# A change to a kernel

A Trainium2 kernel in raw Bass. Each change is traced through the code before it is run; then its result is given, and at the end why.

## The inputs

From the reference program:

~~~python
D_MODEL = 1024
BATCH = 1
SEQ = 256
DEPTH = 2
DEC_BATCH = 1
DEC_SEQ = 1024
PAST_LEN = 512
GRID_W = 64
MLA_HEADS = 4
QK_NOPE = 128
QK_ROPE = 64
V_HEAD = 128
Q_RANK = 256
KV_RANK = 128
MLA_WIDTH = MLA_HEADS * V_HEAD
CONV_GROUPS = 4
CONV_WIDTH = 256
CONV_K = 3
CMLP_GROUPS = 4
CMLP_WIDTH = 256
CHUNK = 128
MIX_WIDTH = MLA_WIDTH + CONV_WIDTH + CMLP_WIDTH
IN_WIDTH = Q_RANK + KV_RANK + QK_ROPE + 3 * CONV_WIDTH + 2 * CMLP_WIDTH
N_EXPERTS = 16
EC_FACTOR = 2
EXPERT_FF = D_MODEL // 2
ROPE_BASE = 10000.0
EPS = 1e-6
Q_BLOCK = 128
kernel_name = "hybrid_mla_conv_gmlp_ec_diffusion_step"
_drawn_inputs = setup_inputs
def setup_inputs(seed: int = 0) -> dict:
    key = jax.random.key(seed)
    ks = jax.random.split(key, 26)
    f32 = jnp.float32
    def nrm(k, shape, scale):
        return jax.random.normal(k, shape, f32) * scale
    return {
        "x_prompt": nrm(ks[0], (BATCH, SEQ, D_MODEL), 1.0),
        "x_sample": nrm(ks[1], (DEC_BATCH, DEC_SEQ, D_MODEL), 1.0),
        "cache_ckv": nrm(ks[2], (DEC_BATCH, DEPTH, PAST_LEN, KV_RANK), 1.0),
        "cache_krope": nrm(ks[3], (DEC_BATCH, DEPTH, PAST_LEN, QK_ROPE), 1.0),
        "c": nrm(ks[4], (DEC_BATCH, D_MODEL), 1.0),
        "c_ctx": nrm(ks[5], (D_MODEL,), 1.0),
        "w_ada": nrm(ks[6], (DEPTH, D_MODEL, 6 * D_MODEL), 0.5 * D_MODEL ** -0.5),
        "b_ada": nrm(ks[7], (DEPTH, 6 * D_MODEL), 0.02),
        "norm1_g": 1.0 + nrm(ks[8], (DEPTH, D_MODEL), 0.05),
        "norm2_g": 1.0 + nrm(ks[9], (DEPTH, D_MODEL), 0.05),
        "w_in": nrm(ks[10], (DEPTH, D_MODEL, IN_WIDTH), D_MODEL ** -0.5),
        "q_norm_g": 1.0 + nrm(ks[11], (DEPTH, Q_RANK), 0.05),
        "kv_norm_g": 1.0 + nrm(ks[12], (DEPTH, KV_RANK), 0.05),
        "w_uq": nrm(ks[13], (DEPTH, Q_RANK, MLA_HEADS * (QK_NOPE + QK_ROPE)), Q_RANK ** -0.5),
        "w_ukv": nrm(ks[14], (DEPTH, KV_RANK, MLA_HEADS * (QK_NOPE + V_HEAD)), KV_RANK ** -0.5),
        "conv_w": nrm(ks[15], (DEPTH, CONV_K, CONV_WIDTH), CONV_K ** -0.5),
        "spatial_w": nrm(ks[16], (DEPTH, CMLP_GROUPS, CHUNK, CHUNK), CHUNK ** -0.5),
        "spatial_b": 1.0 + nrm(ks[17], (DEPTH, CMLP_GROUPS, CHUNK), 0.1),
        "w_out": nrm(ks[18], (DEPTH, MIX_WIDTH, D_MODEL), MIX_WIDTH ** -0.5),
        "w_router": nrm(ks[19], (DEPTH, D_MODEL, N_EXPERTS), D_MODEL ** -0.5),
        "w_gate": nrm(ks[20], (DEPTH, N_EXPERTS, D_MODEL, EXPERT_FF), D_MODEL ** -0.5),
        "w_up": nrm(ks[21], (DEPTH, N_EXPERTS, D_MODEL, EXPERT_FF), D_MODEL ** -0.5),
        "w_down": nrm(ks[22], (DEPTH, N_EXPERTS, EXPERT_FF, D_MODEL), EXPERT_FF ** -0.5),
        "final_norm_g": 1.0 + nrm(ks[23], (D_MODEL,), 0.05),
    }
def setup_inputs(seed=0):
    import zlib
    import numpy as np
    out = dict(_drawn_inputs(seed))
    spreads = {}
    factors = {'cache_ckv': 7.129, 'cache_krope': 8.0, 'norm2_g': 3.54, 'q_norm_g': 8.0}
    for name, (base, spread) in spreads.items():
        noise = np.random.default_rng([zlib.crc32(name.encode()), seed]).standard_normal(out[name].shape)
        drawn = base * np.exp(spread * noise) if base else spread * noise
        out[name] = __import__('jax').numpy.asarray(drawn.astype(out[name].dtype))
    for name, factor in factors.items():
        out[name] = (out[name] * factor).astype(out[name].dtype)
    return out
~~~

## The kernel

This version passes the check below. Parts that the changes do not touch are left out, as marked.

~~~python
from contextlib import ExitStack
import numpy as np
import concourse.bass as bass
from concourse import mybir
F32 = mybir.dt.float32
U32 = mybir.dt.uint32
ALU = mybir.AluOpType
ACT = mybir.ActivationFunctionType
AX = mybir.AxisListType.X
P = 128
DEPTH, D = 2, 1024
NP, NS, PAST = 256, 1024, 512
T = NP + NS
NT = T // P
PT = NP // P
KD = D // P
HEADS, NOPE, ROPE, VH = 4, 128, 64, 128
QR, KVR = 256, 128
E, FF = 16, 512
CAP_P, CAP_S = 2 * NP // E, 2 * NS // E
SLOTS = CAP_P + CAP_S
EPS = 1e-6
SCALE = float(NOPE + ROPE) ** -0.5
# ... lines 24 to 34 left out
LANDED = {"in0": (0, 1), "in1": (1, 1), "in2": (2, 1), "in3": (0, 2), "up": (1, 3), "out0": (2, 2), "out1": (0, 3)}
SLOT_DMAS = [19, 19, 18]
# ... lines 37 to 51 left out
ROUND_AT = [0]
# ... lines 53 to 55 left out
class Steps:
    def __init__(self, eng, sem):
        self.eng, self.sem, self.n = eng, sem, 0
    def done(self, ins):
        ins.then_inc(self.sem, 1)
        self.n += 1
        self.eng.wait_ge(self.sem, self.n)
# ... lines 63 to 71 left out
def backbone(nc, x_prompt, x_sample, cache_ckv, cache_krope, c, c_ctx, w_ada, b_ada, norm1_g, norm2_g, w_in,
             q_norm_g, kv_norm_g, w_uq, w_ukv, conv_w, spatial_w, spatial_b, w_out, w_router, w_gate, w_up,
             w_down, final_norm_g, rope_cos, rope_sin, y_prompt, y_sample, new_ckv, new_krope):
    x_dram = nc.dram_tensor("x_dram", (T, D), F32, kind="Internal").ap()
    xn_dram = nc.dram_tensor("xn_dram", (T, D), F32, kind="Internal").ap()
    mod_dram = nc.dram_tensor("mod_dram", (DEPTH, 2, 6 * D), F32, kind="Internal").ap()
    with ExitStack() as ctx:
        def sb(name, shape, dt=F32):
            return ctx.enter_context(nc.sbuf_tensor(name, shape, dt))
        def sem(name):
            return ctx.enter_context(nc.semaphore(name))
        ring = sb("ring", [P, 3, 4096])
        r1 = sb("r1", [P, 10496])
        lat = sb("lat", [P, 6144])
        r2 = sb("r2", [P, 9216])
        mix = sb("mix", [P, KD, T])
        cos = sb("cos", [ROPE, NS])
        sin = sb("sin", [ROPE, NS])
        ident = sb("ident", [P, P])
# ... lines 91 to 93 left out
        mod_t = sb("mod_t", [P, 96])
        vec_t = sb("vec_t", [P, 25])
        scale1 = sb("scale1", [P, 2, KD])
        scale2 = sb("scale2", [P, 2, KD])
        w_r = sb("w_r", [P, KD, E])
        ss = sb("ss", [P, NT])
        ss_act = sb("ss_act", [P, NT])
        eps = sb("eps", [P, 1])
        rms_lat = sb("rms_lat", [P, 2 * NT])
        inv_lat = sb("inv_lat", [P, 2 * NT])
        rstd = sb("rstd", [P, NT])
        stat = sb("stat", [P, 8])
        pmax = sb("pmax", [P, 2])
        nmax = sb("nmax", [P, 2])
# ... lines 108 to 117 stand in the diff
        c_t = sb("c_t", [P, 16])
        PS = ctx.enter_context(nc.psum_tensor("PS", [P, 8, 512], F32))
        def psum(bank, n, rows=P):
            return PS[0:rows, bank, 0:n]
        def psum_wide(bank, n, rows=P):
            return PS[0:rows, :, :].rearrange("p b n -> p (b n)")[:, bank * 512:bank * 512 + n]
        hT = r1[:, 0:KD * T].rearrange("p (k t) -> p k t", k=KD)
        QN = r1[:, 0:T]
        QPE = r1[0:ROPE, T:2 * T]
# ... lines 127 to 133 stand in the diff
        CQ = lat[:, 0:2560].rearrange("p (k t) -> p k t", k=2)
        CKV = lat[:, 2560:2560 + KEYS]
        KR = lat[0:ROPE, 4352:4352 + KEYS]
        aff = lat[0:E, 0:T]
        top_v = lat[0:E, 1280:1280 + SLOTS]
        top_f = lat[0:E, 1440:1440 + SLOTS]
        XT = [r2[:, D * i:D * (i + 1)] for i in range(4)]
        junk = r2[:, 4096:5120]
        GC = [r2[:, T * i:T * (i + 1)] for i in range(2)]
        XC = [r2[:, T * (2 + i):T * (3 + i)] for i in range(2)]
        VT = [r2[:, 5120:6400], r2[:, 0:T]]
# ... lines 145 to 149 left out
        raw_kr = mix[:, 0, 512:768].rearrange("p (t d) -> p t d", t=4)
        ctx_out = mix[:, 1, 0:256].rearrange("p (t d) -> p t d", t=2)
        ctx_kr_out = mix[:, 1, 256:384].rearrange("p (t d) -> p t d", t=2)
        SQ = r2[:, 0:2560].rearrange("p (k t) -> p k t", k=2)
        SQK = r2[:, 2560:3840]
        DG = r2[:, 3840:3840 + 2560].rearrange("p (t q) -> p t q", q=P)
        SHUF = r1[0:ROPE, 6144:7168]
        Pr = [r2[:, 1536 * i:1536 * (i + 1)] for i in range(2)]
        PTr = [r2[:, 3072 * (i + 1):3072 * (i + 2)].rearrange("p (k q) -> p k q", k=12) for i in range(2)]
        XD = [r2[:, D * i:D * (i + 1)] for i in range(2)]
        XO = [r2[:, D * (2 + i):D * (3 + i)] for i in range(2)]
# ... lines 161 to 171 stand in the diff
        W_UKV = ring[:, 1, 1536:2560]
        W_OUT = [ring[:, LANDED[f"out{n}"][0], :].rearrange("p (k n) -> p k n", k=KD) for n in range(2)]
        W_G = ring[:, 0, :].rearrange("p (k n) -> p k n", k=KD)
        W_U = ring[:, 1, :].rearrange("p (k n) -> p k n", k=KD)
        W_D = ring[:, 2, :].rearrange("p (k n) -> p k n", k=4)
        consts_landed = sem("consts_landed")
        ident_zero = sem("ident_zero")
        ident_ready = sem("ident_ready")
# ... lines 180 to 186 left out
        landed = [sem(f"unit_landed{i}") for i in range(3)]
# ... lines 188 to 224 left out
        g_landed = sem("g_landed")
# ... lines 226 to 236 left out
        lexp_ready = sem("lexp_ready")
        aff_ready = sem("aff_ready")
        aff_turned = sem("aff_turned")
# ... lines 240 to 245 stand in the diff
        xs_landed = sem("xs_landed")
        xs_turned = sem("xs_turned")
        xst_ready = sem("xst_ready")
        xst_ready2 = sem("xst_ready2")
        gate_summed = sem("gate_summed")
        silu_ready = sem("silu_ready")
# ... lines 252 to 258 stand in the diff
        conv_done = sem("conv_done")
        act_own = sem("act_own")
        rms_ready = sem("rms_ready")
# ... lines 262 to 268 left out
        fy_stored = [sem(f"fy_stored{i}") for i in range(2)]
        block = ctx.enter_context(nc.Block())
        def at(layer, per_layer, n):
# ... lines 272 to 277 stand in the diff
        w_in_src = w_in.rearrange("l (k p) n -> l p k n", p=P)
        w_uq_src = w_uq.rearrange("l (k p) n -> l p k n", p=P)
        w_out_src = w_out.rearrange("l (k p) (h n) -> l h p k n", p=P, h=2)
# ... lines 281 to 284 left out
        def _(sp):
# ... lines 286 to 295 left out
            def unit(slot, *pairs):
                for dst, src in pairs:
                    sp.dma_start(dst, src).then_inc(landed[slot], 16)
            for l in range(DEPTH):
                sp.wait_ge(gate_summed, l * E + 1)
                unit(0, (W_IN[0], w_in_src[l, :, :, 0:448]))
                sp.wait_ge(up_summed, l * E + 1)
# ... lines 303 to 315 left out
                with sp.Fori(0, E) as e:
                    sp.wait_ge(gate_summed, l * E + e + 1)
                    unit(0, (W_G, w_g_src[l, e]))
                    sp.wait_ge(up_summed, l * E + e + 1)
                    unit(1, (W_U, w_u_src[l, e]))
                    sp.wait_ge(down_summed, l * E + e + 1)
                    unit(2, (W_D, w_d_src[l, e]))
        @block.gpsimd
        def _(pool):
            pool.memset(ident[:, :], 0.0).then_inc(ident_zero, 1)
            pool.wait_ge(ident_zero, 1)
            pool.affine_select(out=ident[:, :], in_=ident[:, :], compare_op=ALU.not_equal, fill=1.0, base=0,
# ... lines 328 to 334 stand in the diff
                pool.sem_inc(pool_waited, 1)
            for l in range(DEPTH):
                pool.wait_ge(ada_copied, 12 * (l + 1))
                pool.dma_start(mod_dram[l], ada_o).then_inc(ada_stored, 16)
            pool.wait_ge(ada_stored, 16 * DEPTH)
            for l in range(DEPTH):
                pool.wait_ge(ye_added, at(l, 32 * E, 32))
                for dst, src in ((mod_rows[:, :], mod_dram[l].rearrange("g (v p) -> (g v) p", p=P)),
# ... lines 343 to 348 left out
                    pool.dma_start(dst, src).then_inc(vec_landed, 16)
                for t in range(NT):
                    if t >= 4:
                        pool.wait_ge(h_turned, at(l, 3 * KD, KD if t < 6 else 2 * KD))
                    pool.dma_start(XT[t % 4], x_tiles[t]).then_inc(xt_landed[t % 4], 16)
                for dst, src in ((raw_ckv, cache_ckv[0, l].rearrange("(t p) d -> p t d", p=P)),
                                 (raw_kr, cache_krope[0, l].rearrange("(t p) d -> p t d", p=P))):
                    pool.dma_start(dst, src).then_inc(cache_landed, 16)
# ... lines 357 to 361 left out
                for i, n in enumerate(QTILES):
                    keys = keys_of(ITEMS[n])[1]
                    pool.wait_ge(inv_ready, at(l, NQ, i + 1))
                    pool.wait_ge(item_used, at(l, NI, n + 1))
                    pool.tensor_scalar(Pr[i % 2][:, 0:keys], Pr[i % 2][:, 0:keys], pinv[:, i % 2:i % 2 + 1], None,
# ... lines 367 to 375 stand in the diff
                    pool.dma_start(XD[t % 2], x_tiles[t]).then_inc(xd_landed[t % 2], 16)
                load_xd(0)
                load_xd(1)
# ... lines 379 to 383 left out
                    pool.wait_ge(xn2_ready, at(l, NT, t + 1))
                    pool.dma_start(xn_tiles[t], XN[t % 2]).then_inc(xn_stored[t % 2], 16)
# ... lines 386 to 425 stand in the diff
            for t in range(NT):
                pool.wait_ge(fy_ready, t + 1)
                dst = y_prompt[0, t * P:(t + 1) * P, :] if t < PT else y_sample[0, (t - PT) * P:(t - PT + 1) * P, :]
                pool.dma_start(dst, XO[t % 2]).then_inc(fy_stored[t % 2], 16)
# ... lines 430 to 435 left out
        def _(pe):
            for signal in (gate_summed, up_summed, down_summed):
                pe.sem_inc(signal, 1)
            pe.wait_ge(ident_ready, 4)
            pe.wait_ge(c_landed, 32)
            pe.transpose(psum(7, 16), c_rows[:, :], ident[0:16, 0:16]).then_inc(c_turned, 1)
            pe.wait_ge(c_ready, 1)
            for n in range(12 * DEPTH):
# ... lines 444 to 449 left out
                pe.matmul(psum(s, 512, 2), ones[0:1, 0:2], ada_b[s], start=False, stop=True).then_inc(ada_summed, 1)
            def unit_landed(l, name):
                slot, n = LANDED[name]
                pe.wait_ge(landed[slot], l * (16 * SLOT_DMAS[slot]) + 16 * n)
            for l in range(DEPTH):
                pe.wait_ge(vec_landed, at(l, 112, 112))
                pe.transpose(psum(6, 96), mod_rows[:, :], ident[0:96, 0:96]).then_inc(vec_turned, 1)
                pe.transpose(psum(7, 25), vec_rows[:, :], ident[0:25, 0:25]).then_inc(vec_turned, 1)
# ... lines 458 to 479 left out
                for b, (name, u, c0, w) in enumerate(BLOCKS):
# ... lines 481 to 485 left out
                    base = 3 * (b % 2)
# ... lines 487 to 536 left out
                def parts(n):
                    kind, h, t = ITEMS[n]
                    base = 3 * (n % 2)
# ... lines 540 to 548 left out
                    elif kind in ("qn", "qp"):
                        c0, w = (h * 192, NOPE) if kind == "qn" else (h * 192 + NOPE, ROPE)
# ... lines 551 to 567 left out
                def turns(i):
                    keys = keys_of(ITEMS[QTILES[i]])[1]
                    pe.wait_ge(p_ready, at(l, NQ, i + 1))
                    for r in range(ROUND_AT[i + 1] - ROUND_AT[i]):
                        done = ROUND_AT[i] + r
                        if done:
                            pe.wait_ge(pt_ready, at(l, ROUNDS, done))
# ... lines 575 to 604 left out
                for s in range(NT + 3):
# ... lines 606 to 625 left out
                    if 0 <= t < NT:
# ... lines 627 to 629 left out
                        for k in range(KD):
                            ins = pe.matmul(psum(6, E), H2[t % 2][:, k, :], w_r[:, k, :], start=(k == 0),
                                            stop=(k == KD - 1))
                        ins.then_inc(log_summed, 1)
                    t = s - 3
                    if 0 <= t < NT:
                        pe.wait_ge(aff_ready, at(l, NT, t + 1))
# ... lines 637 to 654 stand in the diff
                    for par in range(2):
# ... lines 656 to 681 stand in the diff
            act.wait_ge(c_turned, 1)
            act.activation(c_t[:, :], psum(7, 16), ACT.Silu).then_inc(c_ready, 1)
            for n in range(12 * DEPTH):
# ... lines 685 to 687 left out
                act.activation(ada_o[:, 512 * (n % 12):512 * (n % 12 + 1)], psum(n % 2, 512, 2), ACT.Copy)\
                    .then_inc(ada_copied, 1)
            own = Steps(act, act_own)
            act.wait_ge(ident_ready, 4)
            for l in range(DEPTH):
# ... lines 693 to 699 left out
                for t0, tiles, g in GROUP_CHUNKS:
# ... lines 701 to 704 left out
                    for k in range(KD):
                        if n % 2 == 0:
                            act.wait_ge(h_turned, at(l, 3 * KD, n + 1))
                            act.activation(hT[:, k, t0 * P:(t0 + tiles) * P], psum(n % 4, tiles * P), ACT.Identity,
                                           bias=mod_t[:, g * 48 + k:g * 48 + k + 1],
                                           scale=scale1[:, g, k:k + 1]).then_inc(h_ready, 1)
                        n += 1
                act.wait_ge(cache_turned, at(l, 2, 2))
                act.activation(CKV[:, NP:NP + PAST], psum(6, 512), ACT.Copy).then_inc(cache_ready, 1)
                act.activation(KR[:, NP:NP + PAST], psum(7, 512, ROPE), ACT.Copy).then_inc(cache_ready, 1)
                for b, (name, u, c0, w) in enumerate(BLOCKS):
                    base = 3 * (b % 2)
                    act.wait_ge(blk_summed, at(l, NB, b + 1))
                    if name in ("ckv", "kpe"):
                        dst = CKV if name == "ckv" else KR
# ... lines 720 to 722 left out
                    else:
                        dst = {"cq0": CQ[:, 0, :], "cq1": CQ[:, 1, :], "gb0": mix[:, 4, :], "gb1": mix[:, 5, :],
# ... lines 725 to 728 left out
                        act.activation(dst, psum_wide(base, T, w), ACT.Copy).then_inc(blk_copied, 1)
                    if name == "gc0":
                        act.wait_ge(sp_turned, at(l, 1, 1))
                        act.activation(WST, psum(6, 512), ACT.Copy).then_inc(sp_ready, 1)
# ... lines 733 to 740 left out
                act.activation(rms_lat[:, NT:2 * NT], PS[:, 0, NT:2 * NT], ACT.Sqrt, bias=eps[:, :],
                               scale=1.0 / KVR).then_inc(rms_ready, 1)
# ... lines 743 to 746 left out
                for n in range(NI + TAIL + 1):
                    pair = pair_at(n)
                    if pair is not None:
# ... lines 750 to 753 left out
                        act.activation(mix[:, h, t * P:(t + 2) * P], psum(7, 256), ACT.Copy).then_inc(o_copied, 1)
# ... lines 755 to 757 left out
                    base = 3 * (n % 2)
                    if kind == "s":
# ... lines 760 to 764 left out
                        act.activation(Pr[i % 2][:, 0:keys], psum_wide(base, keys), ACT.Exp,
                                       bias=nmax[:, i % 2:i % 2 + 1], scale=SCALE,
                                       accum_out=psum_row[:, i % 2:i % 2 + 1]).then_inc(item_used, 1)
                    else:
                        act.wait_ge(item_summed, at(l, NI, n + 1))
                        dst, w = {"qn": (QN, T), "qp": (QPE, T), "k0": (KN[:, 0:1536], 1536),
# ... lines 771 to 773 left out
                        act.activation(dst, psum_wide(base, w, rows), ACT.Copy).then_inc(item_used, 1)
                for s in range(NT + 3):
# ... lines 776 to 779 left out
                    if 0 <= t < NT:
# ... lines 781 to 784 left out
                        for k in range(KD // 2):
                            ins = act.activation(H2[t % 2][:, k, :], PS[:, 4 + k // 4, (k % 4) * P:(k % 4 + 1) * P],
                                                 ACT.Identity, bias=mod_t[:, g * 48 + 24 + k:g * 48 + 25 + k],
                                                 scale=scale2[:, g, k:k + 1])
                        ins.then_inc(h2_ready, 1)
                    t = s - 2
                    if 0 <= t < NT:
# ... lines 792 to 794 left out
                        act.activation(logit[:, t % 2, :], psum(6, E), ACT.Exp, bias=nmax[:, t % 2:t % 2 + 1],
                                       accum_out=psum_row[:, t % 2:t % 2 + 1]).then_inc(lexp_ready, 1)
                    t = s - 3
# ... lines 798 to 811 stand in the diff
                    for par in range(2):
                        e = ee * 2 + par
                        act.wait_ge(gate_summed, l * E + e + 2)
                        for b in range(2):
                            src = PS[:, b, :].rearrange("p (b s) -> p b s", b=2)[:, :, 0:SLOTS]
                            ins = act.activation(SG[:, 2 * b:2 * b + 2, :], src, ACT.Silu)
                        ins.then_inc(silu_ready, 1)
                        modulate_rows(e + 1, 1 - par)
            for t in range(NT):
                act.wait_ge(fx_landed[t % 2], 16 * (t // 2 + 1))
                own.done(act.activation(junk_d, XD[t % 2], ACT.Square, accum_out=ss_act[:, t:t + 1]))
                act.activation(ss[:, t:t + 1], ss_act[:, t:t + 1], ACT.Sqrt, bias=eps[:, :], scale=1.0 / D)\
                    .then_inc(fss_ready, 1)
# ... lines 825 to 831 stand in the diff
                dve.wait_ge(vec_turned, at(l, 2, 2))
                step(dve.tensor_copy(mod_t[:, :], psum(6, 96)))
                step(dve.tensor_copy(vec_t[:, :], psum(7, 25)))
                for g in range(2):
                    for scale, v, gain in ((scale1, 1, 0), (scale2, 4, 8)):
                        ins = dve.scalar_tensor_tensor(out=scale[:, g, :], in0=mod_t[:, g * 48 + v * 8:g * 48 + v * 8 + 8],
                                                       scalar=1.0, in1=vec_t[:, gain:gain + 8], op0=ALU.add,
                                                       op1=ALU.mult)
# ... lines 840 to 842 left out
                for t0, tiles, g in GROUP_CHUNKS:
                    for t in range(t0, t0 + tiles):
                        dve.wait_ge(ss_ready, at(l, NT, t + 1))
                        step(dve.reciprocal(rstd[:, t:t + 1], ss[:, t:t + 1]))
                        dve.tensor_scalar(XT[t % 4], XT[t % 4], rstd[:, t:t + 1], None, ALU.mult).then_inc(xn_ready, 1)
                    for k in range(KD):
                        if n % 2 == 1:
                            dve.wait_ge(h_turned, at(l, 3 * KD, n + 1))
                            dve.tensor_scalar(hT[:, k, t0 * P:(t0 + tiles) * P], psum(n % 4, tiles * P),
                                              scale1[:, g, k:k + 1], mod_t[:, g * 48 + k:g * 48 + k + 1], ALU.mult,
                                              ALU.add).then_inc(h_ready2, 1)
# ... lines 854 to 871 left out
                for cg in range(2):
                    u = mix[:, 6 + cg, :].rearrange("p (t q) -> p t q", q=P)
                    for t in range(0, NT, 2):
                        m = cg * 5 + t // 2
                        dve.wait_ge(spat_summed, at(l, 10, m + 1))
                        src = PS[:, 6 + m % 2, :].rearrange("p (t g q) -> p t g q", t=2, g=2)
# ... lines 878 to 905 left out
                rotate(KR[:, NP + PAST:KEYS]).then_inc(lat_ready, 1)
                for n in range(NI + TAIL + 1):
                    i = turned_at(n)
                    if i is not None:
                        keys = keys_of(ITEMS[QTILES[i]])[1]
                        for r in range(ROUND_AT[i + 1] - ROUND_AT[i]):
                            m = min(4, keys // P - 4 * r)
                            dve.wait_ge(p_turned, at(l, ROUNDS, ROUND_AT[i] + r + 1))
                            dve.tensor_copy(PTr[(i // 2) % 2][:, 4 * r:4 * r + m, (i % 2) * P:(i % 2 + 1) * P],
                                            psum(6, m * P).rearrange("p (k q) -> p k q", q=P)).then_inc(pt_ready, 1)
# ... lines 916 to 918 left out
                    if kind == "qp":
                        dve.wait_ge(item_used, at(l, NI, n + 1))
                        rotate(QPE[:, NP:T]).then_inc(qp_ready, 1)
                    if kind == "s":
# ... lines 923 to 925 left out
                        step(dve.tensor_reduce(pmax[:, i % 2:i % 2 + 1], psum_wide(3 * (n % 2), keys), AX, ALU.max))
                        dve.tensor_scalar(nmax[:, i % 2:i % 2 + 1], pmax[:, i % 2:i % 2 + 1], -SCALE, None,
                                          ALU.mult).then_inc(max_ready, 1)
                        dve.wait_ge(item_used, at(l, NI, n + 1))
# ... lines 930 to 936 stand in the diff
                        dve.wait_ge(out_summed, at(l, NT, s + 1))
                        dve.wait_ge(xd_landed[s % 2], at(l, 16 * NT // 2, 16 * (s // 2 + 1)))
# ... lines 939 to 941 left out
                        step(dve.tensor_tensor(XO[s % 2], psum_wide(2 * (s % 2), D), g1[:, g, :], ALU.mult))
                        dve.tensor_tensor(XO[s % 2], XO[s % 2], XD[s % 2], ALU.add).then_inc(xo_ready, 1)
                        dve.wait_ge(ss2_ready, at(l, NT, s + 1))
                        step(dve.reciprocal(rstd[:, s:s + 1], ss[:, s:s + 1]))
# ... lines 946 to 948 left out
                        dve.tensor_scalar(XN[s % 2], XO[s % 2], rstd[:, s:s + 1], None, ALU.mult).then_inc(xn2_ready, 1)
                    t = s - 1
                    if 0 <= t < NT:
# ... lines 952 to 955 left out
                        for k in range(KD // 2, KD):
                            ins = dve.tensor_scalar(H2[t % 2][:, k, :], PS[:, 4 + k // 4, (k % 4) * P:(k % 4 + 1) * P],
                                                    scale2[:, g, k:k + 1], mod_t[:, g * 48 + 24 + k:g * 48 + 25 + k],
                                                    ALU.mult, ALU.add)
                        ins.then_inc(h2_ready, 1)
                    t = s - 2
                    if 0 <= t < NT:
                        dve.wait_ge(log_summed, at(l, NT, t + 1))
                        step(dve.tensor_reduce(pmax[:, t % 2:t % 2 + 1], psum(6, E), AX, ALU.max))
                        dve.tensor_scalar(nmax[:, t % 2:t % 2 + 1], pmax[:, t % 2:t % 2 + 1], -1.0, None,
                                          ALU.mult).then_inc(lmax_ready, 1)
                        dve.wait_ge(lexp_ready, at(l, NT, t + 1))
                        step(dve.reciprocal(pinv[:, t % 2:t % 2 + 1], psum_row[:, t % 2:t % 2 + 1]))
# ... lines 969 to 1017 stand in the diff
                dve.wait_ge(fss_ready, t + 1)
                dve.reciprocal(rstd[:, t:t + 1], ss[:, t:t + 1]).then_inc(f_own, 1)
# ... lines 1020 to 1022 left out
                dve.scalar_tensor_tensor(out=XO[t % 2], in0=XD[t % 2], scalar=rstd[:, t:t + 1], in1=g1[:, 0, :],
                                         op0=ALU.mult, op1=ALU.mult).then_inc(fy_ready, 1)
# ... lines 1025 to 1046 left out
~~~

## The check

Each version is built for the chip and then run in the instruction-level simulator with its race detector on. The run must end, and the outputs must be finite and agree with the reference within bounds. A version can fail by a data race, a semaphore race, a deadlock, NaN or inf, wrong values, a read of memory that it has not written, or a refusal by the build. The simulator fills memory that was never written with NaN and refuses most reads of bytes that still belong to an earlier tile.

## Change 1, to the kernel above

~~~diff
--- before.py
+++ after.py
@@ -108,10 +108,13 @@
         psum_row = sb("psum_row", [P, 2])
         pinv = sb("pinv", [P, 2])
         logit = sb("logit", [P, 2, E])
-        idx_f = sb("idx_f", [P, 2, E])
-        gate_t = sb("gate_t", [P, 2, E])
-        idx_u = sb("idx_u", [P, 2, E + 2], U32)
-        gcol = sb("gcol", [P, 2], U32)
+        gate_s = sb("gate_s", [P, E])
+        gate_p = sb("gate_p", [P, E])
+        idx_s = sb("idx_s", [P, E + 2], U32)
+        idx_q = sb("idx_q", [P, 4], U32)
+        idx_p = sb("idx_p", [P, E], U32)
+        jcol = sb("jcol", [P, 1])
+        gcol = sb("gcol", [P, 1], U32)
         scol = sb("scol", [P, 2], U32)
         top_i = sb("top_i", [E, SLOTS], U32)
         c_rows = sb("c_rows", [16, P])
@@ -127,7 +130,8 @@
         KN = r1[:, 2 * T:2 * T + KEYS]
         V = r1[:, 2 * T + KEYS:2 * T + 2 * KEYS]
         g1 = r1[:, 0:2048].rearrange("p (g d) -> p g d", g=2)
-        g2 = r1[:, 2048:4096].rearrange("p (g d) -> p g d", g=2)
+        g2s = r1[:, 2048:3072]
+        g2p = r1[:, 3072:3328]
         ada_w = [r1[:, 4096 * i:4096 * (i + 1)].rearrange("p (k n) -> p k n", k=KD) for i in range(2)]
         ada_b = [r2[0:1, 512 * i:512 * (i + 1)] for i in range(2)]
         ada_o = r2[0:2, 1024:1024 + 6 * D]
@@ -161,11 +165,15 @@
         junk_d = r2[:, 4096:5120]
         XN = [r2[:, D * (5 + i):D * (6 + i)] for i in range(2)]
         H2 = [r2[:, D * (7 + i):D * (8 + i)].rearrange("p (k t) -> p k t", k=KD) for i in range(2)]
-        XS = [r2[:, 0:D], r2[0:CAP_P, D:2 * D]]
+        XS = r2[:, 0:D]
         XST = [r2[:, 2048 + 1280 * i:3328 + 1280 * i].rearrange("p (k s) -> p k s", k=KD) for i in range(2)]
         SG = r2[:, 4608:5248].rearrange("p (b s) -> p b s", b=4)
         HID = r2[:, 5248:5888].rearrange("p (b s) -> p b s", b=4)
-        YE = [r2[:, 6144:7168], r2[0:CAP_P, 7168:8192]]
+        YES = r2[:, 6144:7168]
+        YEP = r2[:, 7168:7424]
+        mix_flat = mix[:, :, :].rearrange("p k t -> p (k t)")
+        XSP = mix_flat[:, 0:KD * 544].rearrange("p (k s) -> p k s", k=KD)
+        XQ = [mix_flat[:, 4352 + D * q:4352 + D * (q + 1)] for q in range(4)]
         W_IN = [ring[:, LANDED[f"in{u}"][0], 0:KD * w].rearrange("p (k n) -> p k n", k=KD)
                 for u, (_, w) in enumerate(W_IN_UNITS)]
         W_UQ = ring[:, 1, 0:1536].rearrange("p (k n) -> p k n", k=2)
@@ -240,6 +248,14 @@
         afft_ready = sem("afft_ready")
         top_ready = sem("top_ready")
         top_turned = sem("top_turned")
+        ptab_turned = sem("ptab_turned")
+        ptab_ready = sem("ptab_ready")
+        xq_landed = [sem(f"xq_landed{q}") for q in range(4)]
+        xq_turned = sem("xq_turned")
+        xsp_ready = sem("xsp_ready")
+        xsp_copied = sem("xsp_copied")
+        up_half = sem("up_half")
+        down_p_summed = sem("down_p_summed")
         route_ready = sem("route_ready")
         gcol_ready = sem("gcol_ready")
         scol_ready = sem("scol_ready")
@@ -252,7 +268,8 @@
         up_summed = sem("up_summed")
         hid_ready = sem("hid_ready")
         down_summed = sem("down_summed")
-        ye_ready = sem("ye_ready")
+        ys_ready = sem("ys_ready")
+        yp_ready = sem("yp_ready")
         ye_added = sem("ye_added")
         dve_own = sem("dve_own")
         pool_waited = sem("pool_waited")
@@ -272,6 +289,7 @@
             return layer * per_layer + n
         x_tiles = x_dram.rearrange("(t p) d -> t p d", p=P)
         xn_tiles = xn_dram.rearrange("(t p) d -> t p d", p=P)
+        x_quarters = x_dram.rearrange("t (j c) -> (t j) c", j=4)
         ada_src = w_ada.rearrange("l (k p) (n f) -> l n p k f", p=P, f=512)
         ada_bsrc = b_ada.rearrange("l (n f) -> l n f", f=512)
         mod_dst = mod_dram.rearrange("l g (n f) -> l n g f", f=512)
@@ -328,7 +346,7 @@
                                pattern=[[-1, P]], channel_multiplier=1).then_inc(ident_ready, 1)
             pool.memset(ones[:, :], 1.0).then_inc(ident_ready, 1)
             pool.memset(eps[:, :], EPS).then_inc(ident_ready, 1)
-            pool.memset(idx_u[:, :, :], 0).then_inc(ident_ready, 1)
+            pool.memset(idx_s[:, :], 0).then_inc(ident_ready, 1)
             pool.dma_start(x_dram[0:NP, :], x_prompt[0]).then_inc(ye_added, 16)
             pool.dma_start(x_dram[NP:T, :], x_sample[0]).then_inc(ye_added, 16)
             def stand_alone():
@@ -367,9 +385,13 @@
                                        ALU.mult).then_inc(p_ready, 1)
                 pool.wait_ge(o_summed, at(l, NQ // 2, NQ // 2))
                 for g in range(2):
-                    for v, dst in ((2, g1), (5, g2)):
-                        pool.dma_start(dst[:, g, :], mod_dram[l, g:g + 1, v * D:(v + 1) * D].to_broadcast([P, D]))\
-                            .then_inc(g_landed, 16)
+                    pool.dma_start(g1[:, g, :], mod_dram[l, g:g + 1, 2 * D:3 * D].to_broadcast([P, D]))\
+                        .then_inc(g_landed, 16)
+                pool.dma_start(g2s, mod_dram[l, 1:2, 5 * D:6 * D].to_broadcast([P, D])).then_inc(g_landed, 16)
+                for j in range(4):
+                    pool.dma_start(g2p[32 * j:32 * j + 32, :],
+                                   mod_dram[l, 0:1, 5 * D + 256 * j:5 * D + 256 * (j + 1)].to_broadcast([32, 256]))\
+                        .then_inc(g_landed, 16)
                 def load_xd(t):
                     if t >= 2:
                         pool.wait_ge(xo_ready, at(l, NT, t - 1))
@@ -386,40 +408,50 @@
                 for s in range(2):
                     pool.wait_ge(xn_stored[s], at(l, 16 * NT // 2, 16 * NT // 2))
                     pool.wait_ge(xo_stored[s], at(l, 16 * NT // 2, 16 * NT // 2))
-                pool.wait_ge(route_ready, at(l, 1, 1))
+                pool.wait_ge(ptab_ready, at(l, 1, 1))
+                for q in range(4):
+                    pool.indirect_dma_start(XQ[q], None, xn_dram, bass.IndirectOffsetOnAxis(idx_q[:, q:q + 1], 0))\
+                        .then_inc(xq_landed[q], 16)
                 def gather(e):
-                    for g in range(2):
-                        ins = pool.tensor_copy(gcol[:, g:g + 1], idx_u[:, g, bass.ds(e, 1)])
-                    ins.then_inc(gcol_ready, 1)
+                    pool.tensor_copy(gcol[:, :], idx_s[:, bass.ds(e, 1)]).then_inc(gcol_ready, 1)
                     pool.wait_ge(gcol_ready, l * (E + 2) + e + 1)
                     stand_alone()
-                    pool.indirect_dma_start(XS[0], None, xn_dram, bass.IndirectOffsetOnAxis(gcol[:, 0:1], 0))\
+                    pool.indirect_dma_start(XS, None, xn_dram, bass.IndirectOffsetOnAxis(gcol[:, :], 0))\
                         .then_inc(xs_landed, 16)
-                    pool.indirect_dma_start(XS[1], None, xn_dram,
-                                            bass.IndirectOffsetOnAxis(gcol[0:CAP_P, 1:2], 0)).then_inc(xs_landed, 16)
+                def add_prompt_slots(e, par):
+                    pool.tensor_copy(XST[par][:, :, CAP_S:SLOTS], XSP[:, :, bass.ds(e * CAP_P, CAP_P)])\
+                        .then_inc(xsp_copied, 1)
+                pool.wait_ge(route_ready, at(l, 1, 1))
                 gather(0)
+                pool.wait_ge(xsp_ready, at(l, 4, 4))
+                add_prompt_slots(0, 0)
                 pool.wait_ge(xs_turned, l * (E + 1) + 1)
                 gather(1)
-                with pool.Fori(0, E) as e:
-                    pool.wait_ge(xs_turned, l * (E + 1) + e + 2)
-                    stand_alone()
-                    gather(e + 2)
-                    pool.wait_ge(ye_added, l * (32 * E) + e * 32 + 32)
-                    stand_alone()
-                    for g in range(2):
-                        ins = pool.tensor_copy(scol[:, g:g + 1], idx_u[:, g, bass.ds(e, 1)])
-                    ins.then_inc(scol_ready, 1)
-                    pool.wait_ge(scol_ready, l * E + e + 1)
-                    pool.wait_ge(ye_ready, l * E + e + 2)
-                    stand_alone()
-                    pool.indirect_dma_start(x_dram, bass.IndirectOffsetOnAxis(scol[:, 0:1], 0), YE[0], None,
-                                            compute_op=ALU.add).then_inc(ye_added, 16)
-                    pool.indirect_dma_start(x_dram, bass.IndirectOffsetOnAxis(scol[0:CAP_P, 1:2], 0), YE[1], None,
-                                            compute_op=ALU.add).then_inc(ye_added, 16)
+                with pool.Fori(0, E // 2) as ee:
+                    for par in range(2):
+                        e = ee * 2 + par
+                        pool.wait_ge(xs_turned, l * (E + 1) + e + 2)
+                        stand_alone()
+                        add_prompt_slots(e + 1, 1 - par)
+                        gather(e + 2)
+                        pool.wait_ge(ye_added, l * (32 * E) + e * 32 + 32)
+                        stand_alone()
+                        pool.tensor_copy(scol[:, 0:1], idx_s[:, bass.ds(e, 1)])
+                        pool.tensor_copy(scol[:, 1:2], idx_p[:, bass.ds(e, 1)]).then_inc(scol_ready, 1)
+                        pool.wait_ge(scol_ready, l * E + e + 1)
+                        pool.wait_ge(yp_ready, l * E + e + 2)
+                        stand_alone()
+                        pool.indirect_dma_start(x_quarters, bass.IndirectOffsetOnAxis(scol[:, 1:2], 0), YEP, None,
+                                                compute_op=ALU.add).then_inc(ye_added, 16)
+                        pool.wait_ge(ys_ready, l * E + e + 2)
+                        stand_alone()
+                        pool.indirect_dma_start(x_dram, bass.IndirectOffsetOnAxis(scol[:, 0:1], 0), YES, None,
+                                                compute_op=ALU.add).then_inc(ye_added, 16)
                 pool.wait_ge(ye_added, l * (32 * E) + 32 * E + 32)
-                pool.wait_ge(xs_landed, (l + 1) * 32 * (E + 2))
+                pool.wait_ge(xs_landed, (l + 1) * 16 * (E + 2))
                 pool.wait_ge(xst_ready, at(l, E + 1, E + 1))
                 pool.wait_ge(xst_ready2, at(l, E + 1, E + 1))
+                pool.wait_ge(xsp_copied, at(l, E + 1, E + 1))
             pool.dma_start(g1[:, 0, :], final_norm_g[None, :].to_broadcast([P, D])).then_inc(fg_landed, 16)
             for t in range(2):
                 pool.dma_start(XD[t % 2], x_tiles[t]).then_inc(fx_landed[t % 2], 16)
@@ -637,18 +669,30 @@
                         if t >= 1:
                             pe.wait_ge(afft_ready, at(l, NT, t))
                         pe.transpose(psum(7, P, E), logit[:, t % 2, :], ident[:, :]).then_inc(aff_turned, 1)
-                pe.wait_ge(top_ready, at(l, 1, 1))
-                for q, src in enumerate((top_f, top_v)):
-                    pe.transpose(PS[:, 5, q * 64:q * 64 + E], src[:, CAP_P:SLOTS], ident[0:E, 0:E])
-                    ins = pe.transpose(PS[0:CAP_P, 5, q * 64 + E:q * 64 + 2 * E], src[:, 0:CAP_P], ident[0:E, 0:E])
-                ins.then_inc(top_turned, 1)
-                pe.wait_ge(route_ready, at(l, 1, 1))
+                pe.wait_ge(top_ready, at(l, 2, 1))
+                for j in range(4):
+                    r = slice(32 * j, 32 * j + 32)
+                    pe.matmul(PS[r, 5, 0:4], top_f[:, 0:CAP_P], ident[0:E, j:E:4], start=True, stop=True)
+                    pe.matmul(PS[r, 5, 16:16 + E], top_f[:, 0:CAP_P], ident[0:E, 0:E], start=True, stop=True)
+                    ins = pe.matmul(PS[r, 5, 32:32 + E], top_v[:, 0:CAP_P], ident[0:E, 0:E], start=True, stop=True)
+                ins.then_inc(ptab_turned, 1)
+                for q in range(4):
+                    pe.wait_ge(xq_landed[q], at(l, 16, 16))
+                    if q >= 2:
+                        pe.wait_ge(xsp_ready, at(l, 4, q - 1))
+                    for k in range(KD):
+                        ins = pe.transpose(PS[:, 2 * (q % 2) + k // 4, (k % 4) * P:(k % 4 + 1) * P],
+                                           XQ[q][:, k * P:(k + 1) * P], ident[:, :])
+                    ins.then_inc(xq_turned, 1)
+                pe.wait_ge(top_ready, at(l, 2, 2))
+                pe.transpose(PS[:, 5, 64:64 + E], top_f[:, CAP_P:SLOTS], ident[0:E, 0:E])
+                pe.transpose(PS[:, 5, 80:80 + E], top_v[:, CAP_P:SLOTS], ident[0:E, 0:E]).then_inc(top_turned, 1)
+                pe.wait_ge(xsp_ready, at(l, 4, 4))
                 def turn_rows(n):
-                    pe.wait_ge(xs_landed, l * (32 * (E + 2)) + n * 32 + 32)
+                    pe.wait_ge(xs_landed, l * (16 * (E + 2)) + n * 16 + 16)
                     for k in range(KD):
-                        out = PS[:, 4 + k // 2, (k % 2) * 256:(k % 2) * 256 + SLOTS]
-                        pe.transpose(out[:, 0:P], XS[0][:, k * P:(k + 1) * P], ident[:, :])
-                        ins = pe.transpose(out[:, P:SLOTS], XS[1][:, k * P:(k + 1) * P], ident[0:CAP_P, 0:CAP_P])
+                        ins = pe.transpose(PS[:, 6 + k // 4, (k % 4) * P:(k % 4 + 1) * P], XS[:, k * P:(k + 1) * P],
+                                           ident[:, :])
                     ins.then_inc(xs_turned, 1)
                 turn_rows(0)
                 with pe.Fori(0, E // 2) as ee:
@@ -656,26 +700,38 @@
                         e = ee * 2 + par
                         pe.wait_ge(xst_ready, l * (E + 1) + e + 1)
                         pe.wait_ge(xst_ready2, l * (E + 1) + e + 1)
-                        for slot, first, w, base, signal in ((0, 3, W_G, 0, gate_summed), (1, 3, W_U, 2, up_summed)):
-                            pe.wait_ge(landed[slot], l * (16 * SLOT_DMAS[slot]) + e * 16 + 16 * (first + 1))
-                            for b in range(4):
-                                for k in range(KD):
-                                    ins = pe.matmul(PS[:, base + b // 2, (b % 2) * 256:(b % 2) * 256 + SLOTS],
-                                                    w[:, k, b * P:(b + 1) * P], XST[par][:, k, :], start=(k == 0),
-                                                    stop=(k == KD - 1))
-                            ins.then_inc(signal, 1)
-                            if slot == 0:
-                                pe.wait_ge(ye_ready, l * E + e + 1)
-                                turn_rows(e + 1)
+                        pe.wait_ge(xsp_copied, l * (E + 1) + e + 1)
+                        pe.wait_ge(yp_ready, l * E + e + 1)
+                        pe.wait_ge(landed[0], l * (16 * SLOT_DMAS[0]) + e * 16 + 64)
+                        for b in range(4):
+                            for k in range(KD):
+                                ins = pe.matmul(PS[:, b // 2, (b % 2) * 256:(b % 2) * 256 + SLOTS],
+                                                W_G[:, k, b * P:(b + 1) * P], XST[par][:, k, :], start=(k == 0),
+                                                stop=(k == KD - 1))
+                        ins.then_inc(gate_summed, 1)
+                        pe.wait_ge(landed[1], l * (16 * SLOT_DMAS[1]) + e * 16 + 64)
+                        for b in range(4):
+                            for k in range(KD):
+                                ins = pe.matmul(PS[:, 2 + b // 2, (b % 2) * 256:(b % 2) * 256 + SLOTS],
+                                                W_U[:, k, b * P:(b + 1) * P], XST[par][:, k, :], start=(k == 0),
+                                                stop=(k == KD - 1))
+                            if b == 1:
+                                ins.then_inc(up_half, 1)
+                        ins.then_inc(up_summed, 1)
+                        turn_rows(e + 1)
                         pe.wait_ge(landed[2], l * (16 * SLOT_DMAS[2]) + e * 16 + 48)
-                        pe.wait_ge(hid_ready, l * E + e + 1)
-                        pe.wait_ge(xst_ready, l * (E + 1) + e + 2)
-                        pe.wait_ge(xst_ready2, l * (E + 1) + e + 2)
-                        for base, m, s0 in ((4, P, 0), (6, CAP_P, P)):
-                            for n in range(2):
-                                for k in range(4):
-                                    ins = pe.matmul(psum(base + n, 512, m), HID[:, k, s0:s0 + m],
-                                                    W_D[:, k, n * 512:(n + 1) * 512], start=(k == 0), stop=(k == 3))
+                        for k in range(4):
+                            if k % 2 == 0:
+                                pe.wait_ge(hid_ready, l * (2 * E) + e * 2 + 1 + k // 2)
+                            for j in range(4):
+                                ins = pe.matmul(PS[32 * j:32 * j + 32, 0, 0:256], HID[:, k, CAP_S:SLOTS],
+                                                W_D[:, k, 256 * j:256 * (j + 1)], start=(k == 0), stop=(k == 3))
+                        ins.then_inc(down_p_summed, 1)
+                        pe.wait_ge(ys_ready, l * E + e + 1)
+                        for n in range(2):
+                            for k in range(4):
+                                ins = pe.matmul(psum(4 + n, 512), HID[:, k, 0:CAP_S], W_D[:, k, n * 512:(n + 1) * 512],
+                                                start=(k == 0), stop=(k == 3))
                         ins.then_inc(down_summed, 1)
         @block.scalar
         def _(act):
@@ -798,14 +854,18 @@
                     if 0 <= t < NT:
                         act.wait_ge(aff_turned, at(l, NT, t + 1))
                         act.activation(aff[:, t * P:(t + 1) * P], psum(7, P, E), ACT.Copy).then_inc(afft_ready, 1)
+                for q in range(4):
+                    act.wait_ge(xq_turned, at(l, 4, q + 1))
+                    for k in range(KD):
+                        ins = act.activation(XSP[:, k, q * P:(q + 1) * P],
+                                             PS[:, 2 * (q % 2) + k // 4, (k % 4) * P:(k % 4 + 1) * P], ACT.Identity,
+                                             bias=mod_t[:, 24 + k:25 + k], scale=scale2[:, 0, k:k + 1])
+                    ins.then_inc(xsp_ready, 1)
                 def modulate_rows(n, par):
                     act.wait_ge(xs_turned, l * (E + 1) + n + 1)
                     for k in range(KD // 2):
-                        for g, s0, m in ((1, 0, CAP_S), (0, CAP_S, CAP_P)):
-                            c0 = (k % 2) * 256 + s0
-                            ins = act.activation(XST[par][:, k, s0:s0 + m], PS[:, 4 + k // 2, c0:c0 + m], ACT.Identity,
-                                                 bias=mod_t[:, g * 48 + 24 + k:g * 48 + 25 + k],
-                                                 scale=scale2[:, g, k:k + 1])
+                        ins = act.activation(XST[par][:, k, 0:CAP_S], PS[:, 6, k * P:(k + 1) * P], ACT.Identity,
+                                             bias=mod_t[:, 72 + k:73 + k], scale=scale2[:, 1, k:k + 1])
                     ins.then_inc(xst_ready, 1)
                 modulate_rows(0, 0)
                 with act.Fori(0, E // 2) as ee:
@@ -825,7 +885,10 @@
         @block.vector
         def _(dve):
             own = Steps(dve, dve_own)
-            dve.sem_inc(ye_ready, 1)
+            dve.sem_inc(ys_ready, 1)
+            dve.sem_inc(yp_ready, 1)
+            for j in range(4):
+                own.done(dve.memset(jcol[32 * j:32 * j + 32, :], float(j)))
             for l in range(DEPTH):
                 def step(ins):
                     own.done(ins)
@@ -930,7 +993,7 @@
                         if i >= 2:
                             dve.wait_ge(p_ready, at(l, NQ, i - 1))
                         dve.reciprocal(pinv[:, i % 2:i % 2 + 1], psum_row[:, i % 2:i % 2 + 1]).then_inc(inv_ready, 1)
-                dve.wait_ge(g_landed, at(l, 64, 64))
+                dve.wait_ge(g_landed, at(l, 112, 112))
                 for s in range(NT + 3):
                     if s < NT:
                         g = 0 if s < PT else 1
@@ -969,49 +1032,53 @@
                         dve.tensor_scalar(logit[:, t % 2, :], logit[:, t % 2, :], pinv[:, t % 2:t % 2 + 1], None,
                                           ALU.mult).then_inc(aff_ready, 1)
                 dve.wait_ge(afft_ready, at(l, NT, NT))
-                for first, n, slot0, cap in ((0, NP, 0, CAP_P), (NP, NS, CAP_P, CAP_S)):
-                    a = aff[:, first:first + n]
-                    for j in range(slot0, slot0 + cap, 8):
-                        step(dve.max(top_v[:, j:j + 8], a))
-                        step(dve.max_index(top_i[:, j:j + 8], top_v[:, j:j + 8], a))
-                        step(dve.match_replace(a, top_v[:, j:j + 8], a, -1.0))
-                dve.tensor_scalar(top_f[:, 0:CAP_P], top_i[:, 0:CAP_P], 0.0, None, ALU.add)
+                def top(a, slot):
+                    step(dve.max(top_v[:, slot:slot + 8], a))
+                    step(dve.max_index(top_i[:, slot:slot + 8], top_v[:, slot:slot + 8], a))
+                    step(dve.match_replace(a, top_v[:, slot:slot + 8], a, -1.0))
+                for j in range(0, CAP_P, 8):
+                    top(aff[:, 0:NP], j)
+                dve.tensor_scalar(top_f[:, 0:CAP_P], top_i[:, 0:CAP_P], 0.0, None, ALU.add).then_inc(top_ready, 1)
+                for j in range(CAP_P, SLOTS, 8):
+                    top(aff[:, NP:T], j)
+                    if j == CAP_P + 8:
+                        dve.wait_ge(ptab_turned, at(l, 1, 1))
+                        dve.tensor_copy(idx_q[:, :], PS[:, 5, 0:4])
+                        dve.tensor_scalar(idx_p[:, :], PS[:, 5, 16:16 + E], 4.0, jcol[:, :], ALU.mult, ALU.add)
+                        dve.tensor_copy(gate_p[:, :], PS[:, 5, 32:32 + E]).then_inc(ptab_ready, 1)
                 dve.tensor_scalar(top_f[:, CAP_P:SLOTS], top_i[:, CAP_P:SLOTS], float(NP), None, ALU.add)\
                     .then_inc(top_ready, 1)
                 dve.wait_ge(top_turned, at(l, 1, 1))
-                dve.tensor_copy(idx_u[:, 0, 0:E], PS[:, 5, 0:E])
-                dve.tensor_copy(idx_u[0:CAP_P, 1, 0:E], PS[0:CAP_P, 5, E:2 * E])
-                dve.tensor_copy(gate_t[:, 0, :], PS[:, 5, 64:64 + E])
-                dve.tensor_copy(gate_t[0:CAP_P, 1, :], PS[0:CAP_P, 5, 64 + E:64 + 2 * E]).then_inc(route_ready, 1)
+                dve.tensor_copy(idx_s[:, 0:E], PS[:, 5, 64:64 + E])
+                dve.tensor_copy(gate_s[:, :], PS[:, 5, 80:80 + E]).then_inc(route_ready, 1)
                 dve.wait_ge(route_ready, at(l, 1, 1))
                 def modulate_rows(n, par):
                     dve.wait_ge(xs_turned, l * (E + 1) + n + 1)
                     for k in range(KD // 2, KD):
-                        for g, s0, m in ((1, 0, CAP_S), (0, CAP_S, CAP_P)):
-                            c0 = (k % 2) * 256 + s0
-                            ins = dve.tensor_scalar(XST[par][:, k, s0:s0 + m], PS[:, 4 + k // 2, c0:c0 + m],
-                                                    scale2[:, g, k:k + 1],
-                                                    mod_t[:, g * 48 + 24 + k:g * 48 + 25 + k], ALU.mult, ALU.add)
+                        ins = dve.tensor_scalar(XST[par][:, k, 0:CAP_S], PS[:, 7, (k - 4) * P:(k - 3) * P],
+                                                scale2[:, 1, k:k + 1], mod_t[:, 72 + k:73 + k], ALU.mult, ALU.add)
                     ins.then_inc(xst_ready2, 1)
                 modulate_rows(0, 0)
                 with dve.Fori(0, E // 2) as ee:
                     for par in range(2):
                         e = ee * 2 + par
-                        modulate_rows(e + 1, 1 - par)
-                        dve.wait_ge(up_summed, l * E + e + 2)
                         dve.wait_ge(silu_ready, l * E + e + 1)
                         for b in range(2):
+                            if b == 0:
+                                dve.wait_ge(up_half, l * E + e + 1)
+                            else:
+                                dve.wait_ge(up_summed, l * E + e + 2)
                             src = PS[:, 2 + b, :].rearrange("p (b s) -> p b s", b=2)[:, :, 0:SLOTS]
-                            ins = dve.tensor_tensor(HID[:, 2 * b:2 * b + 2, :], SG[:, 2 * b:2 * b + 2, :], src,
-                                                    ALU.mult)
-                        ins.then_inc(hid_ready, 1)
+                            dve.tensor_tensor(HID[:, 2 * b:2 * b + 2, :], SG[:, 2 * b:2 * b + 2, :], src,
+                                              ALU.mult).then_inc(hid_ready, 1)
+                        modulate_rows(e + 1, 1 - par)
+                        dve.wait_ge(down_p_summed, l * E + e + 1)
+                        dve.wait_ge(ye_added, l * (32 * E) + e * 32 + 32)
+                        dve.scalar_tensor_tensor(out=YEP, in0=PS[:, 0, 0:256], scalar=gate_p[:, bass.ds(e, 1)], in1=g2p,
+                                                 op0=ALU.mult, op1=ALU.mult).then_inc(yp_ready, 1)
                         dve.wait_ge(down_summed, l * E + e + 2)
-                        dve.wait_ge(ye_added, l * (32 * E) + e * 32 + 32)
-                        for q, (base, m) in enumerate(((4, P), (6, CAP_P))):
-                            ins = dve.scalar_tensor_tensor(out=YE[q], in0=psum_wide(base, D, m),
-                                                           scalar=gate_t[0:m, q, bass.ds(e, 1)], in1=g2[0:m, 1 - q, :],
-                                                           op0=ALU.mult, op1=ALU.mult)
-                        ins.then_inc(ye_ready, 1)
+                        dve.scalar_tensor_tensor(out=YES, in0=psum_wide(4, D), scalar=gate_s[:, bass.ds(e, 1)], in1=g2s,
+                                                 op0=ALU.mult, op1=ALU.mult).then_inc(ys_ready, 1)
             dve.wait_ge(fg_landed, 16)
             for t in range(NT):
                 dve.wait_ge(fx_landed[t % 2], 16 * (t // 2 + 1))
~~~

### Trace

1. Hunks in order.
- Tables: `idx_f`, `gate_t`, `idx_u` and the two-column `gcol` go. `gate_s/p`, `idx_s/q/p`, `jcol` and a one-column `gcol` come.
- `g2` becomes `g2s` (r1 2048:3072) and `g2p` (3072:3328).
- `XS` becomes one tile. `YES`, `YEP`, `XSP` (mix 0:4352) and `XQ` (mix 4352:8448) are new.
- New semaphores, with `ye_ready` split into `ys_ready` and `yp_ready`. `x_quarters` is a view of `x_dram`.
- Pool: seven g loads, four XQ gathers, one gather per expert, prompt columns copied by Pool, loop unrolled by two, two scatters.
- PE: prompt table in bank 5 by column tiles, XQ turns in banks 0-3, row turns in 6-7, prompt down in bank 0, sample down in 4-5.
- ACT: fills XSP, modulates only sample rows from bank 6.
- DVE: `jcol`, split top-k, reads bank 7, two HID signals, separate YEP and YES.

2. Space. The removed tables take 128+128+144+8 = 408 bytes. The new ones take 64+64+72+16+64+4+4 = 288. SBUF shrinks. `mix` holds 8*1280 = 10240 columns and XQ ends at 8448.

3. g loads. g1 gives 2, g2s 1, g2p 4: 7*16 = 112, matching `at(l, 112, 112)`. The sample group is g=1 (the old `1 - q` with q=0), and g2s uses row 1, g2p row 0. Partitions 32j..32j+31 hold columns 256j..256j+255. All are written after the `o_summed` wait, so KN underneath is free.

4. Is the prompt index layout right? `ident[0:E, j:E:4]` is 16x4, so out[32j+s, q] = top_f[4q+j, s]. XQ[q] row 32j+s is expert 4q+j, slot s, and its transpose lands in XSP column 128q+32j+s = 32(4q+j)+s. That is `e * CAP_P + s`. For e=5, q=1, j=1: columns 160..191, which is 5*32. The one-hot products are exact for indices up to 255.

5. Legality of those matmuls. Output starts are 0/32/64/96, and the TensorE page admits those column tiles. K is 16 partitions from 0 on both operands, M=32. Three `start=True` groups share bank 5 per quadrant, but each is a single matmul at disjoint columns, so cleared bits harm nothing.

6. `idx_p` = 4*token + j, on DVE from PSUM to SBUF U32. `jcol` is memset in four quadrants with `own.done` after each. `x_quarters` row 4t+j is token t, columns 256j on, 5120 rows of 256; the maximum index is 4*255+3 = 1023. YEP partition 32j+s uses W_D columns 256j.., g2p likewise, and gate_p[32j+s, e] = top_v[e, s]. They agree.

7. Top-k. `top_ready` rises twice per layer; PE waits 2l+1, then 2l+2. `j == CAP_P + 8` is 40, hit once in range(32,160,8). DVE waits there for `ptab_turned`, which needs only `top_ready` 1, so no cycle. Could PE's transposes to bank 5 (64, 80) meet DVE's reads of columns 0:48? The second `top_ready` increment comes after those reads on strict-FIFO DVE, with stepped instructions between. Ordered.

8. XQ write into mix. Out-projection reads of mix end before `out_summed`, which DVE awaits before `xn2_ready`; Pool awaited ten of those. The `xn_stored` waits cover the xn_dram source. `ptab_ready` sits on the last of three DVE ops, and idx_q is the first of them, so it is complete.

9. PE turns of XQ. q=0 uses banks 0,1; q=1 banks 2,3; q=2 waits `xsp_ready` 1, q=3 waits 2. These are the matching ACT reads. Old XO reads of banks 0-3 precede `top_ready`. Before gate, PE waits `xsp_ready` 4.

10. The pad. XSP is 544 wide with 512 written by ACT. Iteration e=15 copies columns 512..543 for expert 16. Never written? XSP lies within columns 0:4352 of mix, inside heads 0..3, which `act.activation(mix[:, h, ...])` filled. The values are finite and in bounds, and XST[0] is not used by any matmul afterwards.

11. XST hazards. At iteration e Pool, ACT and DVE write XST[1-par] only after `xs_turned` e+2. PE issues turn_rows(e+1) after up of e, so readers of e-1 are done. PE gate e waits `xst_ready`, `xst_ready2` and `xsp_copied`, each at e+1. Pool supplied copies 0 before the loop, then e+1 inside: 17 per layer, as waited at the end.

12. Gathers: 0, 1 and 2..17 = 18 per layer, 16 each; PE waits n*16+16 for n up to 16, Pool drains 18*16. Columns 16 and 17 of idx_s are zero from the memset. Within a layer, gcol is rewritten only after `xs_turned` proves the previous gather ended.

13. PE/DVE/ACT by banks at e=0, 7, 15. Gate writes 0-1 after `yp_ready` e+1 (the previous YEP read). Silu reads 0-1. Up writes 2, signals `up_half`, then writes 3 while DVE reads 2: different banks. Prompt down writes bank 0 after `hid_ready` 2e+1; DVE raised that after `silu_ready` e+1, so ACT has left bank 0. k=2 waits 2e+2. At e=15 that is 32, equal to 2E. Each quadrant starts its own group at k=0, interleaved by j, and the PSUM page calls groups in different quadrants independent.

14. Sample down writes 4-5 after `ys_ready` e+1. Row turns write 6-7 after both modulations of e. ACT reads only 6, DVE only 7. HID and SG are rewritten only after the next gate, behind all down matmuls of e in PE order.

15. Deadlock? At e=0: gate, up, turn_rows(1) needing gather(1), issued after turn 0. DVE does HID, then modulate 1, then YEP, needing `ye_added` 32 from the initial copies. PE then down sample, DVE YES, Pool scatters. For e=7 DVE needs `ye_added` 7*32+32, the six-and-earlier scatters plus the initial pair; this counts experts 0..6, which Pool issued after `ys_ready` 8. Progress holds, and so it does at 15.

16. Scatters. The pair of one expert touches prompt and sample rows, disjoint bytes. The next pair follows YEP's full `ye_added` wait, and the DMA page's accumulate warning is met. scol is rewritten only after the same total. Within a DMA, top-k positions are distinct and j makes quarter rows distinct.

17. Layer change. Pool waits for `ye_added`, `xs_landed`, `xst_ready`, `xst_ready2`, `xsp_copied` before the vector loads, and those gate PE's reuse of banks 6-7 and the raw cache loads into mix. W_D reload waits `down_summed`, behind both down parts.

18. The XQ gathers are issued directly after a wait, without `stand_alone()`. The printed wait has a constant value and the DMA a static operand, so nothing printed refuses it.

19. Weighing. No fault found. The riskiest new access is the prompt down product into bank 0 over gate data; `pe.wait_ge(hid_ready, ...)` behind `silu_ready` closes it. The remaining doubt is the builder's view of the 32-column tiles. The forecast is a pass.

Verdict before the run: it passes the check (chance of passing: 85 in 100).

### Result

The version passed the check. It also gave the right result on a Trainium2 chip.

## Why change 1 passed

A near version failed with a data race:

~~~text
RaceCondition: Serialization hazard (Pool instruction with Q7 core 2 writing SBUF partitions 32-47 then Pool instruction with Q7 core 0 writing SBUF partitions 32-47): the earlier instruction is Pool instruction #9 and engine Pool is only synchronized with Pool instructions through #5 when the current instruction issues; two Q7 cores both reading, or both writing, the same 16 SBUF partitions at the same time can corrupt data and hang the Pool engine (seen on trn2 hardware). Make the Pool engine wait for the earlier instruction's completion before it issues the current one.
Earlier instruction:
[cut]
~~~

From that version to this one:

~~~diff
--- before.py
+++ after.py
@@ -347,6 +347,4 @@
             pool.memset(ones[:, :], 1.0).then_inc(ident_ready, 1)
             pool.memset(eps[:, :], EPS).then_inc(ident_ready, 1)
-            for j in range(4):
-                pool.memset(jcol[32 * j:32 * j + 32, :], float(j))
             pool.memset(idx_s[:, :], 0).then_inc(ident_ready, 1)
             pool.dma_start(x_dram[0:NP, :], x_prompt[0]).then_inc(ye_added, 16)
@@ -890,4 +888,6 @@
             dve.sem_inc(ys_ready, 1)
             dve.sem_inc(yp_ready, 1)
+            for j in range(4):
+                own.done(dve.memset(jcol[32 * j:32 * j + 32, :], float(j)))
             for l in range(DEPTH):
                 def step(ins):
~~~

The change adds `jcol`, filled in four 32-partition pieces. A piece at partition 32 is where Pool could break: Pool's cores are counted from the operand's start, so core 0 writes partitions 32-47, which core 2 writes in an operand starting at 0. The message states the deciding rule: two Q7 cores writing the same 16 partitions need a completion wait between them, even for different bytes. The GPSIMD page says consecutive Pool instructions are no barrier between cores.

The near version issued `pool.memset(jcol[32 * j:32 * j + 32, :], float(j))` right after the full-height memsets of `ones` and `eps`. The message gives core 2, then core 0, on 32-47, with Pool instruction #9 outside the synchronized range. The earlier one is likely the `eps` memset and the later the j=1 piece.

This version fills `jcol` on DVE, which has no Q7 cores: `own.done(dve.memset(jcol[32 * j:32 * j + 32, :], float(j)))`, each followed by a wait on `dve_own`. The new Pool computes shown, on `idx_s`, `gcol`, `scol` and `XST`/`XSP`, all start at partition 0, so each core keeps its own partitions.

The trace in hindsight. The forecast was right. Steps 4, 6 and 13 carry the layout, the quarter-row indices and the reuse of bank 0, and they hold. Step 6 notes `jcol` is "memset in four quadrants with `own.done` after each" on DVE but never asks why the engine matters; the mapping of Pool cores to start partitions is not checked anywhere. Step 18 leaves open whether the XQ gathers may be issued directly after a wait, without `stand_alone()`. The pass settles that doubt for the build, and the accepted and correct chip run also settles step 19's doubt about the 32-column tiles.

To carry over. When a change fills or processes a tile in partition slices, check which engine does it: on Pool, a compute operand that starts at another partition than another Pool compute instruction's and shares 16 partitions with it puts different Q7 cores on those 16 partitions, and where both read or both write them it needs a completion wait or an explicit drain between them.
